# A change to a kernel

A Trainium2 kernel in Tile. Each change is traced through the code before it is run; then its result is given, and at the end why.

## The inputs

From the reference program:

~~~python
D_MODEL = 1024
BATCH = 1
SEQ = 256
DEPTH = 1
HEAD_DIM = 64
ROT_DIM = HEAD_DIM // 4
ROPE_THETA = 500000.0
NORM_EPS = 1e-6
NSA_HEADS = 8
NSA_KV_GROUPS = 2
NSA_GROUP_SIZE = NSA_HEADS // NSA_KV_GROUPS
CMP_BLOCK = 32
CMP_STRIDE = 16
SEL_BLOCK = 64
SEL_TOPN = 16
WINDOW = 512
NSA_Q_CHUNK = 32
MOBA_HEADS = 8
MOBA_BLOCK = 256
MOBA_TOPK = 3
MOBA_Q_CHUNK = 16
D_FF = 4 * D_MODEL
NSA_WIDTH = NSA_HEADS * HEAD_DIM
KV_WIDTH = NSA_KV_GROUPS * HEAD_DIM
MOBA_WIDTH = MOBA_HEADS * HEAD_DIM
OFF_KV = NSA_WIDTH
OFF_GN = OFF_KV + 6 * KV_WIDTH
OFF_M = OFF_GN + 3 * NSA_HEADS
OFF_GM = OFF_M + 3 * MOBA_WIDTH
IN_WIDTH = OFF_GM + 2 * D_MODEL
kernel_name = "hybrid_nsa_moba_gated_block"
_drawn_inputs = setup_inputs
def setup_inputs(seed: int = 0) -> dict:
    key = jax.random.key(seed)
    ks = jax.random.split(key, 17)
    f32 = jnp.float32
    def nrm(k, shape, fan_in):
        return jax.random.normal(k, shape, f32) * (fan_in ** -0.5)
    def gain(k, shape):
        return 1.0 + 0.01 * jax.random.normal(k, shape, f32)
    L = DEPTH
    return {
        "x": jax.random.normal(ks[0], (BATCH, SEQ, D_MODEL), f32),
        "norm1_g": gain(ks[1], (L, D_MODEL)),
        "w_in": nrm(ks[2], (L, D_MODEL, IN_WIDTH), D_MODEL),
        "cmp_pe_k": 0.02 * jax.random.normal(ks[3], (L, CMP_BLOCK, HEAD_DIM), f32),
        "cmp_pe_v": 0.02 * jax.random.normal(ks[4], (L, CMP_BLOCK, HEAD_DIM), f32),
        "cmp_k_w1": nrm(ks[5], (L, CMP_BLOCK * HEAD_DIM, HEAD_DIM), CMP_BLOCK * HEAD_DIM),
        "cmp_k_w2": nrm(ks[6], (L, HEAD_DIM, HEAD_DIM), HEAD_DIM),
        "cmp_v_w1": nrm(ks[7], (L, CMP_BLOCK * HEAD_DIM, HEAD_DIM), CMP_BLOCK * HEAD_DIM),
        "cmp_v_w2": nrm(ks[8], (L, HEAD_DIM, HEAD_DIM), HEAD_DIM),
        "w_up_nsa": nrm(ks[9], (L, NSA_WIDTH, D_MODEL), NSA_WIDTH),
        "w_up_moba": nrm(ks[10], (L, MOBA_WIDTH, D_MODEL), MOBA_WIDTH),
        "w_out": nrm(ks[11], (L, D_MODEL, D_MODEL), D_MODEL),
        "norm2_g": gain(ks[12], (L, D_MODEL)),
        "w_ff1": nrm(ks[13], (L, D_MODEL, D_FF), D_MODEL),
        "w_ff2": nrm(ks[14], (L, D_FF, D_MODEL), D_FF),
        "norm_f_g": gain(ks[15], (D_MODEL,)),
    }
def setup_inputs(seed=0):
    import zlib
    import numpy as np
    out = dict(_drawn_inputs(seed))
    spreads = {}
    factors = {'norm1_g': 8.0, 'cmp_pe_k': 24.138, 'cmp_pe_v': 64.0, 'norm2_g': 32.715, 'norm_f_g': 32.15}
    for name, (base, spread) in spreads.items():
        noise = np.random.default_rng([zlib.crc32(name.encode()), seed]).standard_normal(out[name].shape)
        drawn = base * np.exp(spread * noise) if base else spread * noise
        out[name] = __import__('jax').numpy.asarray(drawn.astype(out[name].dtype))
    for name, factor in factors.items():
        out[name] = (out[name] * factor).astype(out[name].dtype)
    return out
~~~

## The kernel

This version passes the check below.

~~~python
from contextlib import ExitStack
import concourse.bass as bass
import concourse.tile as tile
from concourse import mybir
from concourse._compat import with_exitstack
from concourse.masks import make_identity
F32 = mybir.dt.float32
F32R = mybir.dt.float32r
AF = mybir.ActivationFunctionType
ALU = mybir.AluOpType
AX = mybir.AxisListType.X
NEG = -3.0e38
EPS = 1e-6
NCMP = 15
CHUNKS = (
    [("kva", i, 1536) for i in range(2)]
    + [("kvb", i, 1632) for i in range(2)]
    + [(s, i, 2048) for s in ("q", "qm", "km", "vm") for i in range(2)]
    + [("gm", i, 2048) for i in range(8)]
    + [("upn", i, 2048) for i in range(2)]
    + [("upm", i, 2048) for i in range(2)]
    + [("wout", i, 2048) for i in range(4)]
    + [("ff1", i, 2048) for i in range(16)]
    + [("ff2", i, 2048) for i in range(16)]
)
NCH = len(CHUNKS)
C_KVB, C_Q, C_QM, C_KM, C_VM, C_GM, C_UPN, C_UPM, C_WOUT, C_FF1, C_FF2 = (
    2, 4, 6, 8, 10, 12, 20, 22, 24, 28, 44)
K_MASK, K_COS, K_SIN, K_CMP, K_BDK, K_BDV, K_N = 0, 128, 160, 192, 222, 252, 380
S_G1, S_G2, S_PE, S_W2, S_N = 0, 8, 16, 48, 176
@with_exitstack
def hybrid_layer(ctx: ExitStack, tc: tile.TileContext, xTd, w, w1c, small, const, gf, out):
    nc = tc.nc
    act, dve, pool, pe = nc.scalar, nc.vector, nc.gpsimd, nc.tensor
    PS = bass.MemoryType.PSUM
    wp = ctx.enter_context(tc.tile_pool(name="wp", bufs=3))
    cp = ctx.enter_context(tc.tile_pool(name="cp", bufs=1))
    ps_acc = ctx.enter_context(tc.tile_pool(name="ps_acc", bufs=3, space=PS))
    ps_y = ctx.enter_context(tc.tile_pool(name="ps_y", bufs=1, space=PS))
    at_stack = ExitStack()
    ap_ = at_stack.enter_context(tc.tile_pool(name="att", bufs=1))
    ps_t = at_stack.enter_context(tc.tile_pool(name="ps_t", bufs=2, space=PS))
    ps_s = at_stack.enter_context(tc.tile_pool(name="ps_s", bufs=1, space=PS))
    ctx.enter_context(tc.manual_schedule())
    def acc_tile():
        return ps_acc.tile([128, 512], F32, name="acc")
    def tp_tile():
        return ps_t.tile([128, 512], F32, name="tp")
    raw, hi, lo = {}, {}, {}
    def raw_tile(c):
        raw[c] = wp.tile([128, 2048], F32, name="raw")
    def load_part(c, i, parts):
        sec, j, n = CHUNKS[c]
        a, b = i * n // parts, (i + 1) * n // parts
        nc.sync.dma_start(raw[c][:, a:b], w[sec][j, :, a:b])
    def load(c):
        if c < NCH:
            raw_tile(c)
            load_part(c, 0, 1)
    def split(c, part, parts=2, which=""):
        if c >= NCH:
            return
        n = CHUNKS[c][2]
        if part == 0 and c not in hi:
            hi[c] = wp.tile([128, 2048], F32R, name="whi")
            lo[c] = wp.tile([128, 2048], F32R, name="wlo")
        a, b = part * n // parts, (part + 1) * n // parts
        if which != "l":
            act.activation(hi[c][:, a:b], raw[c][:, a:b], AF.Copy)
        if which != "h":
            dve.tensor_tensor(lo[c][:, a:b], raw[c][:, a:b], hi[c][:, a:b].bitcast(F32),
                              op=ALU.subtract)
    ident = cp.tile([128, 128], F32, name="ident")
    make_identity(nc, ident)
    mhalf = cp.tile([128, 4], F32, name="mhalf")
    pool.memset(mhalf, -0.5)
    ones = cp.tile([128, 2], F32, name="ones")
    pool.memset(ones, 1.0)
    act.activation(mhalf[:, 2:4], mhalf[:, 0:2], AF.Exp)
    warm = ps_y.tile([128, 512], F32, name="yb")
    for _ in range(17):
        pe.transpose(warm[:, 0:128], ident, ident)
    sm = cp.tile([128, S_N], F32, name="sm")
    kc_ = cp.tile([128, K_N], F32, name="kc")
    w1 = ap_.tile([128, 2, 16, 64], F32, name="w1")
    xsq = ap_.tile([128, 8, 256], F32, name="xsq", tag="early")
    xT = cp.tile([128, 8, 256], F32, name="xT")
    raw_tile(0)
    raw_tile(1)
    for k2 in range(4):
        nc.sync.dma_start(xT[:, 2 * k2:2 * k2 + 2, :], xTd[:, 2 * k2:2 * k2 + 2, :])
        if k2 == 0:
            nc.sync.dma_start(sm[:, 0:16], small[:, 0:16])
        for k in (2 * k2, 2 * k2 + 1):
            load_part(k // 4, k % 4, 4)
    load(2)
    nc.sync.dma_start(sm[:, 16:S_N], small[:, 16:S_N])
    nc.sync.dma_start(kc_, const)
    load(3)
    load(4)
    nc.sync.dma_start(w1, w1c)
    g1, g2 = sm[:, S_G1:S_G1 + 8], sm[:, S_G2:S_G2 + 8]
    pe_sb = sm[:, S_PE:S_PE + 32].rearrange("p (s l) -> p s l", s=2)
    w2 = sm[:, S_W2:S_W2 + 128]
    cmask = kc_[:, K_MASK:K_MASK + 128]
    cos = kc_[:, K_COS:K_COS + 32].rearrange("p (t d) -> p t d", t=2)
    sin = kc_[:, K_SIN:K_SIN + 32].rearrange("p (t d) -> p t d", t=2)
    cmpm = kc_[:, K_CMP:K_CMP + 30].rearrange("p (t i) -> p t i", t=2)
    hTh = cp.tile([128, 8, 256], F32R, name="hTh", tag="actH")
    hTl = cp.tile([128, 8, 256], F32R, name="hTl", tag="actL")
    for kt in range(8):
        act.activation(hTh[:, kt, :], xT[:, kt, :], AF.Copy, scale=g1[:, kt:kt + 1])
        dve.scalar_tensor_tensor(hTl[:, kt, :], xT[:, kt, :], g1[:, kt:kt + 1],
                                 hTh[:, kt, :].bitcast(F32), op0=ALU.mult, op1=ALU.subtract)
        split(kt // 4, kt % 4, 4)
    stat = cp.tile([128, 8], F32, name="stat")
    rstd = cp.tile([128, 2], F32, name="rstd")
    for k2 in range(4):
        v = xT[:, 2 * k2:2 * k2 + 2, :]
        pool.tensor_tensor(xsq[:, 2 * k2:2 * k2 + 2, :], v, v, op=ALU.mult)
        if k2:
            pool.tensor_tensor(xsq[:, 0:2, :], xsq[:, 0:2, :], xsq[:, 2 * k2:2 * k2 + 2, :],
                               op=ALU.add)
    def row_norm():
        tp = tp_tile()
        for t in range(2):
            for k in range(2):
                mm(tp[:, 2 * t:2 * t + 2], xsq[:, k, t * 128:(t + 1) * 128], ones, k == 0, k == 1)
        dve.tensor_scalar(stat[:, 0:2], tp[:, 0:4:2], 1.0 / 1024, EPS, op0=ALU.mult, op1=ALU.add)
        pool.tensor_tensor(rstd, stat[:, 0:2], mhalf[:, 0:2], op=ALU.pow)
    ev = []
    def at(pos, f, *a):
        ev.append((pos, f, a))
    def run_slot(mms):
        n = len(mms)
        es = sorted(ev, key=lambda e: e[0])
        ev.clear()
        j = 0
        for i, m in enumerate(mms):
            while j < len(es) and es[j][0] <= i / n:
                es[j][1](*es[j][2])
                j += 1
            m()
        while j < len(es):
            es[j][1](*es[j][2])
            j += 1
    def mm(o, l, r, start, stop):
        pe.matmul(o, l, r, start=start, stop=stop, skip_group_check=True)
    def mm3(o, lh, ll, rh, rl, first, last):
        return [lambda: mm(o, lh, rh, first, False),
                lambda: mm(o, lh, rl, False, False),
                lambda: mm(o, ll, rh, False, last)]
    def xstat(c, n, accs, kts):
        r = []
        h, l = hi[c], lo[c]
        order = [(t, k) for t in range(2) for k in range(4)]
        if c == 0:
            order.sort(key=lambda e: e[1])
        for t, k in order:
            kt = kts[k]
            if True:
                lh, ll = (a[:, kt, t * 128:(t + 1) * 128] for a in (hTh, hTl))
                r += mm3(accs[t][:, :n], lh, ll, h[:, k * n:(k + 1) * n],
                         l[:, k * n:(k + 1) * n], kt == 0, kt == 7)
        return r
    def wstat(o, c, off, nk, ncol, ah, al, ks=None, first=0, last=None):
        r = []
        last = nk - 1 if last is None else last
        for k in (range(nk) if ks is None else ks):
            a = k * ncol + off
            r += mm3(o, hi[c][:, a:a + 128], lo[c][:, a:a + 128], ah[:, k, :], al[:, k, :],
                     k == first, k == last)
        return r
    def split_events(c, hs, ls):
        for i in range(2):
            at(hs[i], split, c + 2, i, 2, "h")
        for i in range(2):
            at(ls[i], split, c + 2, i, 2, "l")
        at(max(ls) + 0.05, load, c + 5)
    def std_events(c):
        split_events(c, (0.0, 0.45), (0.3, 0.46))
    kva = ap_.tile([128, 2, 128], F32, name="kva")
    kcd = ap_.tile([128, 2, 4, 2, 64], F32, name="kcd")
    kvb = ap_.tile([128, 2, 408], F32, name="kvb")
    vm = ap_.tile([128, 2, 512], F32, name="vm")
    tm = {"kva": kva, "kvb": kvb, "vm": vm}
    def evac_tm(sec, t, acc, n):
        if sec == "kva":
            act.activation(kcd[:, t], acc[:, 0:256].rearrange("p (a d) -> p a d", a=4)[:, :, None, :]
                           .to_broadcast([128, 4, 2, 64]), AF.Copy, scale=rstd[:, t:t + 1])
            acc, n = acc[:, 256:384], 128
        act.activation(tm[sec][:, t, :], acc[:, :n], AF.Copy, scale=rstd[:, t:t + 1])
    def rope(z, nh):
        v = z.rearrange("p t (h d) -> p t h d", d=64)
        b = lambda a: a[:, :, None, :].to_broadcast([128, 2, nh, a.shape[-1]])
        ta = ap_.tile([128, 2, 8, 16], F32, name="ropa")[:, :, :nh, :]
        tb = ap_.tile([128, 2, 8, 16], F32, name="ropb")[:, :, :nh, :]
        for t in range(2):
            bb = lambda a: a[:, t, None, :].to_broadcast([128, nh, a.shape[-1]])
            dve.tensor_tensor(ta[:, t], v[:, t, :, 0:16], bb(cos), op=ALU.mult)
            dve.tensor_tensor(tb[:, t, :, 0:8], v[:, t, :, 8:16], bb(sin[:, :, 0:8]), op=ALU.mult)
            dve.tensor_tensor(tb[:, t, :, 8:16], v[:, t, :, 0:8], bb(sin[:, :, 8:16]), op=ALU.mult)
            dve.tensor_tensor(v[:, t, :, 0:16], ta[:, t], tb[:, t], op=ALU.add)
    def transp_heads(src, dst, evac2):
        for i in range(2):
            tp = tp_tile()
            for j in range(2):
                for t in range(2):
                    pe.transpose(tp[:, j * 256 + t * 128:j * 256 + t * 128 + 128],
                                 src[:, t, (2 * i + j) * 128:(2 * i + j + 1) * 128], ident)
            d = dst[:, 2 * i:2 * i + 2, :].rearrange("p a q -> p (a q)")
            if evac2[i] == "a":
                act.activation(d, tp, AF.Copy)
            else:
                dve.tensor_copy(d, tp)
    def transp_k(src, dst):
        tp = tp_tile()
        for t in range(2):
            pe.transpose(tp[:, t * 128:(t + 1) * 128], src[:, t, :], ident)
        act.activation(dst, tp[:, :256], AF.Copy)
    kE = ap_.tile([128, 2, 16, 30], F32, name="kE")
    bdk = ap_.tile([128, 30], F32, name="bdk")
    bdv = ap_.tile([128, 128], F32, name="bdv")
    gl = ap_.tile([128, 4, 30], F32, name="gl")
    gates = ap_.tile([128, 3, 4, 2, 2], F32, name="gates")
    def cmp_gather(s):
        tp = tp_tile()
        for g in range(2):
            for t in range(2):
                pe.transpose(tp[:, g * 256 + t * 128:g * 256 + t * 128 + 128],
                             kcd[:, t, 2 * s + g].rearrange("p a d -> p (a d)"), ident)
        for l2 in range(2):
            p0 = l2 * 64
            v = tp[p0:p0 + 64].rearrange("p (g i l m) -> p g l i m", g=2, l=8, m=2)
            for lh in range(2):
                ls = slice(lh * 8, (lh + 1) * 8)
                o = kE[p0:p0 + 64, s, ls, :].rearrange("p l (g i) -> p g l i", g=2)
                dve.tensor_tensor(
                    o, v[:, :, :, lh:lh + 15, l2],
                    pe_sb[p0:p0 + 64, s, None, ls, None].to_broadcast([64, 2, 8, 15]),
                    op=ALU.add)
    def cmp_mlp1():
        tp = tp_tile()
        for l in range(16):
            for s in range(2):
                mm(tp[s * 64:(s + 1) * 64, 0:30], w1[:, s, l, :], kE[:, s, l, :], l == 0, l == 15)
        act.activation(gl[:, 0], tp[:, 0:30], AF.Copy)
        dve.tensor_tensor(gl[:, 1], gl[:, 0], gl[:, 0], op=ALU.mult)
        dve.tensor_scalar(gl[:, 1], gl[:, 1], 0.044715, 1.0, op0=ALU.mult, op1=ALU.add)
        dve.tensor_tensor(gl[:, 1], gl[:, 1], gl[:, 0], op=ALU.mult)
        act.activation(gl[:, 2], gl[:, 1], AF.Tanh, scale=0.7978845608028654)
        dve.scalar_tensor_tensor(gl[:, 3], gl[:, 2], 1.0, gl[:, 0], op0=ALU.add, op1=ALU.mult)
    def cmp_mlp2():
        tk = tp_tile()
        mm(tk[:, 0:30], w2[0:64, :], gl[0:64, 3, :], True, True)
        dve.tensor_tensor(bdk, tk[:, 0:30], kc_[:, K_BDK:K_BDK + 30], op=ALU.mult)
        tv = tp_tile()
        mm(tv[0:30, 0:128], gl[64:128, 3, :], w2[64:128, :], True, True)
        dve.tensor_tensor(bdv[0:30, :], tv[0:30, 0:128], kc_[0:30, K_BDV:K_BDV + 128],
                          op=ALU.mult)
    def gate_evac():
        for t in range(2):
            g = kvb[:, t, 384:408].rearrange("p (b q h) -> p b q h", b=3, q=4)
            act.activation(gates[:, :, :, t, :], g, AF.Tanh, scale=0.5)
        f = gates.rearrange("p b q t h -> p (b q t h)")
        dve.tensor_scalar(f, f, 1.0, 0.5, op0=ALU.add, op1=ALU.mult)
    qT = ap_.tile([128, 4, 256], F32, name="qT")
    qrT = ap_.tile([128, 4, 256], F32, name="qrT")
    qmT = ap_.tile([128, 4, 256], F32, name="qmT")
    kmT = ap_.tile([128, 4, 256], F32, name="kmT")
    ksT = ap_.tile([128, 256], F32, name="ksT")
    kwT = ap_.tile([128, 256], F32, name="kwT")
    pcs = ap_.tile([128, 4, 2, 2, NCMP], F32, name="pcs")
    pcT = ap_.tile([32, 4, 256], F32, name="pcT")
    st4 = ap_.tile([128, 4, 16], F32, name="st4")
    def cmp_scores():
        tp = tp_tile()
        for p in range(4):
            for t in range(2):
                o = (p * 2 + t) * 30
                mm(tp[:, o:o + 30], qT[:, p, t * 128:(t + 1) * 128], bdk, True, True)
        s4 = tp[:, 0:240].rearrange("p (q t h i) -> p q t h i", q=4, t=2, h=2)
        for t in range(2):
            dve.tensor_tensor(pcs[:, :, t], s4[:, :, t],
                              cmpm[:, t, None, None, :].to_broadcast([128, 4, 2, NCMP]), op=ALU.add)
        s = pcs.rearrange("p q t h i -> p (q t h) i")
        dve.tensor_reduce(st4[:, 0], s, op=ALU.max, axis=AX)
        dve.tensor_scalar(st4[:, 0], st4[:, 0], -1.0e30, None, op0=ALU.max)
        dve.tensor_tensor(s, s, st4[:, 0, :, None].to_broadcast([128, 16, NCMP]), op=ALU.subtract)
        act.activation(s, s, AF.Exp, scale=0.125)
        dve.tensor_reduce(st4[:, 1], s, op=ALU.add, axis=AX)
        dve.tensor_scalar(st4[:, 1], st4[:, 1], 1.0e-30, None, op0=ALU.max)
        dve.reciprocal(st4[:, 2], st4[:, 1])
        dve.tensor_tensor(st4[:, 3], st4[:, 2], gates[:, 0].rearrange("p q t h -> p (q t h)"),
                          op=ALU.mult)
        dve.tensor_tensor(s, s, st4[:, 3, :, None].to_broadcast([128, 16, NCMP]), op=ALU.mult)
    def cmp_probs_t():
        for i in range(2):
            tp = tp_tile()
            for j in range(2):
                for t in range(2):
                    o = j * 256 + t * 128
                    pe.transpose(tp[0:30, o:o + 128],
                                 pcs[:, 2 * i + j, t].rearrange("p h i -> p (h i)"), ident)
            act.activation(pcT[0:30, 2 * i:2 * i + 2, :].rearrange("p a q -> p (a q)"),
                           tp[0:30, :], AF.Copy)
    yTh = {m: ap_.tile([128, 4, 256], F32R, name=f"yTh{m}") for m in "nm"}
    yTl = {m: ap_.tile([128, 4, 256], F32R, name=f"yTl{m}") for m in "nm"}
    UNITS = [("n", p, b) for p in range(4) for b in (1, 2)] + [("m", p, 0) for p in range(4)]
    U = {}
    def u_scores(u):
        kind, p, b = UNITS[u]
        qs = qrT if kind == "n" else qmT
        kk = (ksT if b == 1 else kwT) if kind == "n" else kmT[:, p]
        S = ps_s.tile([128, 2, 512], F32, name="S")
        for q0, a, n in ((128, 128, 256), (0, 0, 128)):
            for j in range(2):
                r = slice(j * 64, (j + 1) * 64)
                mm(S[:, j, a:a + n], qs[r, p, q0:q0 + 128], kk[r, 0:n], True, True)
        d = {"S": S, "P": ap_.tile([128, 2, 384], F32, name="P", bufs=2),
             "st": ap_.tile([128, 4, 4], F32, name="ust", bufs=2)}
        U[u] = d
    def u_max(u):
        S, st = U[u]["S"], U[u]["st"]
        for j in range(2):
            v = S[:, j, :].rearrange("p (a b) -> p a b", a=4)[:, 0:3:2, :]
            dve.tensor_tensor(v, v, cmask[:, None, :].to_broadcast([128, 2, 128]), op=ALU.add)
        dve.tensor_reduce(st[:, 0, 0:2], S[:, :, 0:128], op=ALU.max, axis=AX)
        dve.tensor_reduce(st[:, 0, 2:4], S[:, :, 128:384], op=ALU.max, axis=AX)
        dve.tensor_scalar(st[:, 1], st[:, 0], -0.125, None, op0=ALU.mult)
    def u_exp(u):
        S, st, P = U[u]["S"], U[u]["st"], U[u]["P"]
        for t, a, b in ((0, 0, 128), (1, 128, 384)):
            for j in range(2):
                i = t * 2 + j
                act.activation(P[:, j, a:b], S[:, j, a:b], AF.Exp, scale=0.125,
                               bias=st[:, 1, i:i + 1], accum_out=st[:, 2, i:i + 1])
    def u_norm(u):
        kind, p, b = UNITS[u]
        st, P = U[u]["st"], U[u]["P"]
        dve.tensor_scalar(st[:, 2], st[:, 2], 1.0e-30, None, op0=ALU.max)
        dve.reciprocal(st[:, 3], st[:, 2])
        if kind == "n":
            dve.tensor_tensor(st[:, 3], st[:, 3], gates[:, b, p].rearrange("p t h -> p (t h)"),
                              op=ALU.mult)
        for t, a, c in ((0, 0, 128), (1, 128, 384)):
            for j in range(2):
                i = t * 2 + j
                dve.tensor_scalar(P[:, j, a:c], P[:, j, a:c], st[:, 3, i:i + 1], None,
                                  op0=ALU.mult)
    def u_trans(u):
        P = U[u]["P"]
        PT = ap_.tile([128, 2, 384], F32, name="PT", bufs=2)
        U[u]["PT"] = PT
        for j in range(2):
            tp = tp_tile()
            for src, dst in ((0, 0), (128, 128), (256, 256)):
                pe.transpose(tp[:, dst:dst + 128], P[:, j, src:src + 128], ident)
            if j == 0:
                act.activation(PT[:, j], tp[:, 0:384], AF.Copy)
            else:
                dve.tensor_copy(PT[:, j], tp[:, 0:384])
    ybank = ps_y.tile([128, 512], F32, name="yb").rearrange("p (a q) -> p a q", a=2)
    def u_pv(u):
        kind, p, b = UNITS[u]
        PT = U[u]["PT"]
        y = ybank[:, p % 2]
        first = kind == "m"
        if kind == "n" and b == 1:
            mm(y, bdv[0:30, :], pcT[0:30, p, :], True, False)
        for t, n0 in ((0, 0), (1, 128)):
            for j in range(2):
                if kind == "n":
                    v = kvb[:, t, b * 128 + j * 64:b * 128 + (j + 1) * 64]
                else:
                    v = vm[:, t, (2 * p + j) * 64:(2 * p + j + 1) * 64]
                rhs = PT[:, j, 0:256] if t == 0 else PT[:, j, 256:384]
                mm(y[j * 64:(j + 1) * 64, n0:256], v, rhs, first and t == 0,
                   t == 1 and (kind == "m" or b == 2))
    def u_yevac(u):
        kind, p, b = UNITS[u]
        if kind == "n" and b == 1:
            return
        y = ybank[:, p % 2]
        act.activation(yTh[kind][:, p, :], y, AF.Copy)
        dve.tensor_tensor(yTl[kind][:, p, :], y, yTh[kind][:, p, :].bitcast(F32), op=ALU.subtract)
    def unit_events(s):
        u = s - 8
        if 0 <= u < 12:
            at(0.02, u_scores, u)
            at(0.03, u_max, u)
            at(0.34, u_exp, u)
            at(0.38, u_norm, u)
        if 1 <= u <= 12:
            at(0.25 if u < 12 else 0.1, u_trans, u - 1)
            at(0.8, u_pv, u - 1)
            at(0.9, u_yevac, u - 1)
    groups = [("kva", 0, 384), ("kvb", C_KVB, 408), ("q", C_Q, 512), ("qm", C_QM, 512),
              ("km", C_KM, 512), ("vm", C_VM, 512)]
    for sec, c0, n in groups:
        if sec in ("q", "qm", "km"):
            tm[sec] = ap_.tile([128, 2, 512], F32, name="qtm", bufs=2)
        accs = [acc_tile(), acc_tile()]
        for i in range(2):
            c = c0 + i
            if c == 1:
                split_events(c, (0.6, 0.9), (0.7, 1.1))
                at(0.4, row_norm)
            elif c == 2:
                split_events(c, (0.0, 0.3), (0.5, 0.8))
                at(0.3, cmp_gather, 0)
                at(0.55, cmp_gather, 1)
                at(0.7, rope, kva, 2)
            else:
                std_events(c)
            unit_events(c)
            if c == 3:
                at(0.3, transp_k, kva, ksT)
                at(0.6, cmp_mlp1)
            if c == 4:
                at(0.2, gate_evac)
                at(0.3, rope, kvb[:, :, 0:128], 2)
                at(0.4, cmp_mlp2)
            if c == 5:
                at(0.3, transp_k, kvb[:, :, 0:128], kwT)
            if c == 6:
                at(0.4, transp_heads, tm["q"], qT, "ad")
                at(0.6, rope, tm["q"], 8)
            if c == 7:
                at(0.1, cmp_scores)
                at(0.5, transp_heads, tm["q"], qrT, "ad")
            if c == 8:
                at(0.35, cmp_probs_t)
                at(0.3, rope, tm["qm"], 8)
            if c == 9:
                at(0.25, transp_heads, tm["qm"], qmT, "ad")
            if c == 10:
                at(0.3, rope, tm["km"], 8)
            if c == 11:
                at(0.25, transp_heads, tm["km"], kmT, "ad")
            if i == 1:
                at(0.5, evac_tm, sec, 0, accs[0], n)
                at(1.0, evac_tm, sec, 1, accs[1], n)
            run_slot(xstat(c, n, accs, range(4 * i, 4 * i + 4)))
    sgs = [ap_.tile([128, 8, 256], F32, name="sga", tag="early"),
           ap_.tile([128, 8, 256], F32, name="sgb")]
    rb = ap_.tile([128, 256], F32, name="rb")
    def rstd_rows():
        tp = tp_tile()
        for t in range(2):
            pe.transpose(tp[:, t * 128:(t + 1) * 128], rstd[:, t:t + 1].to_broadcast([128, 128]),
                         ident)
        act.activation(rb, tp[:, 0:256], AF.Copy)
    def gm_evac(i, acc):
        v = sgs[i // 4][:, 2 * (i % 4):2 * (i % 4) + 2, :]
        dve.tensor_tensor(v, acc.rearrange("p (a q) -> p a q", a=2),
                          rb[:, None, :].to_broadcast([128, 2, 256]), op=ALU.mult)
        act.activation(v, v, AF.Tanh, scale=0.5)
    prev = []
    for i in range(8):
        c = C_GM + i
        std_events(c)
        unit_events(c)
        if i == 0:
            at(0.4, rstd_rows)
        for f, a in prev:
            at(0.5, f, *a)
        acc = acc_tile()
        run_slot(wstat(acc[:, 0:256], c, 0, 8, 256, hTh, hTl)
                 + wstat(acc[:, 256:512], c, 128, 8, 256, hTh, hTl))
        prev = [(gm_evac, (i, acc))]
    mxh = cp.tile([128, 8, 256], F32R, name="mxh", tag="actH")
    mxl = cp.tile([128, 8, 256], F32R, name="mxl", tag="actL")
    def upn_evac(m2, acc):
        v = sgs[0][:, 2 * m2:2 * m2 + 2, :].rearrange("p a q -> p (a q)")
        dve.scalar_tensor_tensor(v, v, 1.0, acc, op0=ALU.add, op1=ALU.mult)
    def upm_evac(m2, acc):
        va = sgs[0][:, 2 * m2:2 * m2 + 2, :].rearrange("p a q -> p (a q)")
        vb = sgs[1][:, 2 * m2:2 * m2 + 2, :].rearrange("p a q -> p (a q)")
        h = mxh[:, 2 * m2:2 * m2 + 2, :].rearrange("p a q -> p (a q)")
        l = mxl[:, 2 * m2:2 * m2 + 2, :].rearrange("p a q -> p (a q)")
        dve.scalar_tensor_tensor(vb, vb, 1.0, acc, op0=ALU.add, op1=ALU.mult)
        dve.tensor_tensor(va, va, vb, op=ALU.add)
        act.activation(h, va, AF.Copy, scale=0.5)
        dve.scalar_tensor_tensor(l, va, 0.5, h.bitcast(F32), op0=ALU.mult, op1=ALU.subtract)
    for sec, c0, kind, evac in (("upn", C_UPN, "n", upn_evac), ("upm", C_UPM, "m", upm_evac)):
        for i in range(2):
            c = c0 + i
            lo_pos = (0.1, 0.1) if kind == "n" or i == 0 else (0.6, 0.6)
            split_events(c, (0.0, 0.0), lo_pos)
            unit_events(c)
            for f, a in prev:
                at(0.02, f, *a)
            mms, accs = [], [acc_tile(), acc_tile()]
            for q in range(2):
                for m in range(2):
                    mms += wstat(accs[q][:, m * 256:(m + 1) * 256], c, (2 * q + m) * 128, 4, 512,
                                 yTh[kind], yTl[kind])
            at(0.52, evac, 2 * i, accs[0])
            run_slot(mms)
            prev = [(evac, (2 * i + 1, accs[1]))]
    def two_blocks(c, ah, al, late=8):
        if late < 8:
            outs = [acc_tile()[:, 0:256] for _ in range(2)]
            whole = None
            order = [range(late), range(late, 8)]
        else:
            whole = acc_tile()
            outs = [whole[:, 0:256], whole[:, 256:512]]
            order = [range(8)]
        mms = []
        for ks in order:
            for m in range(2):
                mms += wstat(outs[m], c, m * 128, 8, 256, ah, al, ks=ks, last=7)
        return mms, outs, whole
    x1T = xT
    FB = {}
    def open_ff():
        at_stack.close()
        FB["p"] = ctx.enter_context(tc.tile_pool(name="ff", bufs=1))
        FB["o"] = ctx.enter_context(tc.tile_pool(name="ps_o", bufs=1, space=PS))
        p = FB["p"]
        FB["h2h"] = p.tile([128, 8, 256], F32R, name="h2h")
        FB["h2l"] = p.tile([128, 8, 256], F32R, name="h2l")
        FB["sqh"] = p.tile([128, 32, 256], F32R, name="sqh")
        FB["sql"] = p.tile([128, 32, 256], F32R, name="sql")
        FB["gfb"] = p.tile([128, 1024], F32, name="gfb")
        FB["x1"] = p.tile([128, 2, 1024], F32, name="x1")
        FB["scr"] = p.tile([128, 1024], F32, name="fscr")
        FB["fst"] = p.tile([128, 24], F32, name="fst")
    def wout_evac(i, outs):
        for m in range(2):
            k = 2 * i + m
            dve.tensor_tensor(x1T[:, k, :], xT[:, k, :], outs[m], op=ALU.add)
            act.activation(FB["h2h"][:, k, :], x1T[:, k, :], AF.Copy, scale=g2[:, k:k + 1])
            dve.scalar_tensor_tensor(FB["h2l"][:, k, :], x1T[:, k, :], g2[:, k:k + 1],
                                     FB["h2h"][:, k, :].bitcast(F32), op0=ALU.mult,
                                     op1=ALU.subtract)
    for i in range(4):
        c = C_WOUT + i
        split_events(c, (0.0, 0.1), (0.3, 0.3))
        for f, a in prev:
            at(0.02, f, *a)
        if i == 1:
            at(0.01, open_ff)
            at(0.9, lambda: act.dma_start(FB["gfb"], gf[None, :].to_broadcast([128, 1024])))
        mms, outs, _ = two_blocks(c, mxh, mxl, 6 if i == 0 else 8)
        run_slot(mms)
        prev = [(wout_evac, (i, outs))]
    def ff1_evac(i, outs, whole):
        r = FB["p"].tile([128, 2, 256], F32, name="ur", bufs=2)
        rf = r.rearrange("p a q -> p (a q)")
        h, l = (FB[n][:, 2 * i:2 * i + 2, :].rearrange("p a q -> p (a q)") for n in ("sqh", "sql"))
        if whole is None:
            for m in range(2):
                act.activation(r[:, m], outs[m], AF.Relu)
        else:
            act.activation(rf, whole, AF.Relu)
        dve.tensor_tensor(rf, rf, rf, op=ALU.mult)
        act.activation(h, rf, AF.Copy)
        dve.tensor_tensor(l, rf, h.bitcast(F32), op=ALU.subtract)
    def x1_rows(k2):
        yb = ps_y.tile([128, 512], F32, name="yb")
        v = yb.rearrange("p (t d) -> p t d", t=2)
        for t in range(2):
            for m in range(2):
                pe.transpose(v[:, t, m * 128:(m + 1) * 128],
                             x1T[:, 2 * k2 + m, t * 128:(t + 1) * 128], ident)
        act.activation(FB["x1"][:, :, k2 * 256:(k2 + 1) * 256], v, AF.Copy)
    def rstd2():
        fst = FB["fst"]
        for t in range(2):
            act.activation(FB["scr"], FB["x1"][:, t, :], AF.Square, accum_out=fst[:, t:t + 1])
        dve.tensor_scalar(fst[:, 2:4], fst[:, 0:2], 1.0 / 1024, EPS, op0=ALU.mult, op1=ALU.add)
        dve.reciprocal(fst[:, 4:6], fst[:, 2:4])
    for i in range(16):
        c = C_FF1 + i
        std_events(c)
        for f, a in prev:
            at(0.02, f, *a)
        if 2 <= i < 6:
            at(0.3, x1_rows, i - 2)
        if i == 7:
            at(0.3, rstd2)
        mms, outs, whole = two_blocks(c, FB["h2h"], FB["h2l"], 6 if i == 0 else 8)
        run_slot(mms)
        prev = [(ff1_evac, (i, outs, whole))]
    ops = [[FB["o"].tile([128, 512], F32, name=f"o{t}{n}") for n in range(2)] for t in range(2)]
    fst, x1, scr = FB["fst"], FB["x1"], FB["scr"]
    xo = FB["p"].tile([128, 2, 1024], F32, name="xo")
    def ff2_mms(i, t, n):
        c = C_FF2 + i
        r = []
        for k in range(2):
            kt = 2 * i + k
            lh, ll = (FB[a][:, kt, t * 128:(t + 1) * 128] for a in ("sqh", "sql"))
            a = k * 1024 + n * 512
            r += mm3(ops[t][n], lh, ll, hi[c][:, a:a + 512], lo[c][:, a:a + 512],
                     kt == 0, kt == 31)
        return r
    def final(t, n):
        s = slice(n * 512, (n + 1) * 512)
        v = xo[:, t, s]
        st = fst[:, 8 + 4 * t:12 + 4 * t]
        dve.scalar_tensor_tensor(v, ops[t][n], fst[:, 4 + t:5 + t], x1[:, t, s],
                                 op0=ALU.mult, op1=ALU.add)
        act.activation(scr[:, s], v, AF.Square, scale=1.0 / 32, accum_out=st[:, n:n + 1])
        dve.tensor_tensor(v, v, FB["gfb"][:, s], op=ALU.mult)
        if n == 0:
            dve.tensor_scalar(st[:, 2:3], st[:, 0:1], EPS, None, op0=ALU.add)
            return
        dve.tensor_tensor(st[:, 3:4], st[:, 1:2], st[:, 2:3], op=ALU.add)
        pool.tensor_tensor(st[:, 3:4], st[:, 3:4], mhalf[:, 0:1], op=ALU.pow)
        rows = out[t * 128:(t + 1) * 128, :]
        act.activation(xo[:, t, 0:512], xo[:, t, 0:512], AF.Copy, scale=st[:, 3:4])
        nc.scalar.dma_start(rows[:, 0:512], xo[:, t, 0:512])
        dve.tensor_scalar(v, v, st[:, 3:4], None, op0=ALU.mult)
        nc.sync.dma_start(rows[:, s], v)
    for i in range(15):
        std_events(C_FF2 + i)
        for f, a in prev:
            at(0.02, f, *a)
        prev = []
        if i < 14:
            run_slot([m for t in range(2) for n in range(2) for m in ff2_mms(i, t, n)])
        else:
            for k, (t, n) in enumerate(((0, 0), (0, 1), (1, 0))):
                at(0.25 * k + 0.26, final, t, n)
            run_slot([m for t in range(2) for n in range(2)
                      for m in ff2_mms(14, t, n) + ff2_mms(15, t, n)])
    final(1, 1)
def _blocks(a, rows, cols):
    R, C = a.shape
    a = a.reshape(R // rows, rows // 128, 128, C // cols, cols)
    a = a.transpose(3, 0, 2, 1, 4)
    return a.reshape(-1, 128, rows // 128 * cols)
def _layout(np, inp):
    f = np.float32
    win = np.asarray(inp["w_in"])[0]
    c = np.ascontiguousarray
    kv = win[:, 512:1280].reshape(1024, 6, 128)
    gn = win[:, 1280:1304].reshape(1024, 2, 4, 3).transpose(0, 3, 2, 1).reshape(1024, 24)
    q = win[:, 0:512].reshape(1024, 2, 4, 64).transpose(0, 2, 1, 3).reshape(1024, 512)
    m = win[:, 1304:2840].reshape(1024, 3, 512)
    gm = win[:, 2840:]
    upn = np.asarray(inp["w_up_nsa"])[0].reshape(2, 4, 64, 1024).transpose(1, 0, 2, 3)
    d = {
        "kva": _blocks(np.concatenate([kv[:, 0], kv[:, 1], kv[:, 2]], 1), 512, 384),
        "kvb": _blocks(np.concatenate([kv[:, 4], kv[:, 3], kv[:, 5], gn], 1), 512, 408),
        "q": _blocks(q, 512, 512),
        "qm": _blocks(m[:, 0], 512, 512),
        "km": _blocks(m[:, 1], 512, 512),
        "vm": _blocks(m[:, 2], 512, 512),
        "gm": _blocks(gm, 1024, 256),
        "upn": _blocks(upn.reshape(512, 1024), 512, 512),
        "upm": _blocks(np.asarray(inp["w_up_moba"])[0], 512, 512),
        "wout": _blocks(np.asarray(inp["w_out"])[0], 1024, 256),
        "ff1": _blocks(np.asarray(inp["w_ff1"])[0], 1024, 256),
        "ff2": _blocks(np.asarray(inp["w_ff2"])[0], 256, 1024),
    }
    w1 = np.stack([np.asarray(inp[n])[0].reshape(16, 128, 64).transpose(1, 0, 2)
                   for n in ("cmp_k_w1", "cmp_v_w1")], 1)
    cols = [np.asarray(inp[n])[0].reshape(8, 128).T for n in ("norm1_g", "norm2_g")]
    cols += [np.asarray(inp[n])[0].reshape(16, 128).T for n in ("cmp_pe_k", "cmp_pe_v")]
    w2 = np.concatenate([np.asarray(inp[n])[0] for n in ("cmp_k_w2", "cmp_v_w2")], 0)
    cols += [w2, w2]
    small = np.concatenate(cols, 1)
    t = np.arange(256)
    inv = (500000.0 ** (-np.arange(0, 16, 2) / 16.0)).astype(f)
    ang = (t.astype(f)[:, None] * inv[None, :]).astype(np.float64)
    cos, sin = np.cos(ang).astype(f), np.sin(ang).astype(f)
    rows = lambda a: a.reshape(2, 128, -1).transpose(1, 0, 2).reshape(128, -1)
    r = np.arange(128)
    con = np.zeros((128, K_N), f)
    con[:, K_MASK:K_MASK + 128] = np.where(r[None, :] <= r[:, None], 0.0, NEG)
    con[:, K_COS:K_COS + 32] = rows(np.concatenate([cos, cos], 1))
    con[:, K_SIN:K_SIN + 32] = rows(np.concatenate([-sin, sin], 1))
    end = np.arange(NCMP) * 16 + 31
    con[:, K_CMP:K_CMP + 30] = rows(np.where(end[None, :] <= t[:, None], 0.0, NEG).astype(f))
    con[:, K_BDK:K_BDK + 30] = 0.5 * (r[:, None] // 64 == np.arange(30)[None, :] // 15)
    con[:30, K_BDV:K_BDV + 128] = 0.5 * (np.arange(30)[:, None] // 15 == r[None, :] // 64)
    return ({k: c(v) for k, v in d.items()}, c(w1), c(small), con,
            c(np.asarray(inp["norm_f_g"])),
            c(np.asarray(inp["x"])[0].T.reshape(8, 128, 256).transpose(1, 0, 2)))
def kernel(**inputs):
    import numpy as np
    import concourse.bacc as bacc
    from concourse.bass_utils import run_bass_kernel_spmd
    nc = bacc.Bacc("TRN2", target_bir_lowering=False, num_devices=1)
    w, w1, small, con, gf, xT = _layout(np, inputs)
    arrays = {}
    def ext(name, a):
        arrays[f"in_{name}_dram"] = a
        return nc.dram_tensor(f"in_{name}_dram", a.shape, F32, kind="ExternalInput").ap()
    aps = {k: ext(k, v) for k, v in w.items()}
    args = [ext("xT", xT), aps, ext("w1", w1), ext("small", small), ext("const", con), ext("gf", gf)]
    out = nc.dram_tensor("out_0_dram", (256, 1024), F32, kind="ExternalOutput").ap()
    with tile.TileContext(nc) as tc:
        hybrid_layer(tc, *args, out)
    r = run_bass_kernel_spmd(nc, [arrays], core_ids=[0])
    return r.results[0]["out_0_dram"].reshape(1, 256, 1024)
~~~

## The check

Each version is built for the chip and then run in the instruction-level simulator with its race detector on. The run must end, and the outputs must be finite and agree with the reference within bounds. A version can fail by a data race, a semaphore race, a deadlock, NaN or inf, wrong values, a read of memory that it has not written, or a refusal by the build. The simulator fills memory that was never written with NaN and refuses most reads of bytes that still belong to an earlier tile. Tile gives a tile its slot at its first write; tiles of one tag take their slots in the order in which the code first writes them, while other ready work may be reordered; a deadlock over slots is found when the kernel is built.

## Change 1, to the kernel above

~~~diff
--- before.py
+++ after.py
@@ -118,14 +118,14 @@
     for k2 in range(4):
         v = xT[:, 2 * k2:2 * k2 + 2, :]
         pool.tensor_tensor(xsq[:, 2 * k2:2 * k2 + 2, :], v, v, op=ALU.mult)
-        if k2:
-            pool.tensor_tensor(xsq[:, 0:2, :], xsq[:, 0:2, :], xsq[:, 2 * k2:2 * k2 + 2, :],
-                               op=ALU.add)
+        if k2 == 1:
+            pool.tensor_tensor(xsq[:, 0:2, :], xsq[:, 0:2, :], xsq[:, 2:4, :], op=ALU.add)
+    dve.tensor_tensor(xsq[:, 4:6, :], xsq[:, 4:6, :], xsq[:, 6:8, :], op=ALU.add)
     def row_norm():
         tp = tp_tile()
         for t in range(2):
-            for k in range(2):
-                mm(tp[:, 2 * t:2 * t + 2], xsq[:, k, t * 128:(t + 1) * 128], ones, k == 0, k == 1)
+            for k in (0, 1, 4, 5):
+                mm(tp[:, 2 * t:2 * t + 2], xsq[:, k, t * 128:(t + 1) * 128], ones, k == 0, k == 5)
         dve.tensor_scalar(stat[:, 0:2], tp[:, 0:4:2], 1.0 / 1024, EPS, op0=ALU.mult, op1=ALU.add)
         pool.tensor_tensor(rstd, stat[:, 0:2], mhalf[:, 0:2], op=ALU.pow)
     ev = []
@@ -403,9 +403,15 @@
         accs = [acc_tile(), acc_tile()]
         for i in range(2):
             c = c0 + i
-            if c == 1:
-                split_events(c, (0.6, 0.9), (0.7, 1.1))
-                at(0.4, row_norm)
+            if c == 0:
+                at(0.6, load, 5)
+            elif c == 1:
+                at(0.75, row_norm)
+                for k in range(4):
+                    at(0.76, split, 2, k, 4)
+                for k in range(4):
+                    at(1.1, split, 3, k, 4)
+                at(1.2, load, 6)
             elif c == 2:
                 split_events(c, (0.0, 0.3), (0.5, 0.8))
                 at(0.3, cmp_gather, 0)
~~~

### Trace

1. The hunks, in order.
 - Square loop: the fold of `xsq` tiles on `pool` is now only for k2 == 1 (columns 2:4 into 0:2). A new `dve.tensor_tensor` folds 6:8 into 4:6. SBUF tile `xsq`, tag "early".
 - `row_norm`: k runs over (0, 1, 4, 5), start at k == 0 and stop at k == 5. One "tp" PSUM bank, then `stat` and `rstd`.
 - Group loop: c == 0 loses `std_events(0)` and gets `at(0.6, load, 5)`. c == 1 gets `row_norm` at 0.75 (was 0.4), four quarter splits of chunk 2 at 0.76, four quarter splits of chunk 3 at 1.1, and `load` of 6 at 1.2. Tags "raw", "whi" and "wlo", three slots each.

2. The new sum of squares. After the loop, k2 = 0 wrote tiles 0:2, k2 = 1 wrote 2:4 and folded them in, k2 = 2 wrote 4:6, and k2 = 3 wrote 6:8. The DVE add then forms 4+6 and 5+7. Is any of the eight tiles lost or counted twice? Tiles 0 and 1 hold 0+2 and 1+3, tiles 4 and 5 hold 4+6 and 5+7, and matmuls over 0, 1, 4, 5 take each once. The total is right apart from rounding order.

3. Legality of that add. Both inputs are fp32 SBUF tensors that start at partition 0, so no two start quadrants differ. Shape is [128, 2, 256] on all three operands. The output equals the first input exactly rather than partly overlapping it, and `tensor_tensor` has no 2-port mode. The writers are on Pool and the reader on DVE, and Tile tracks that dependency through the tile's accesses.

4. PSUM flags in `row_norm`. For t = 0 the columns 0:2 get start, add, add, add; then t = 1 starts columns 2:4 in the same bank. Can the second start spoil the first group? The Trainium skill's PSUM page says that a first matmul clears bits, not data, over the bank. Group t = 0 has already issued its fourth matmul, and no later matmul adds to it. Its data stay, and `tp[:, 0:4:2]` reads columns 0 and 2.

5. Raw slots, with `bufs=3`. Chunks 0, 1, 2 take the three slots; 3 follows 0 and 4 follows 1, both already loaded ahead of the splits in the code. Chunk 5 follows 2. Its DMA is now emitted at 0.6 of chunk 0, while the splits that read `raw[2]` come at 0.76 of chunk 1. Does the sync queue hold something those splits need behind `load(5)`? `load(2)` is ahead of it, and `hi[2]` and `lo[2]` take a third slot that is unused. The splits need no later sync DMA, so they can run and release `raw[2]`. The same shape occurs at the start: `load(3)` precedes `split(0, ...)` in code order, and that release also comes from other engines. No cycle follows.

6. Chunks 3 and 6. At 1.1 of chunk 1 the four splits write `hi[3]`, which reuses the slot of `hi[0]`; every matmul of chunk 0 has been emitted by then. `load(6)` at 1.2 takes the slot of `raw[3]`, after its four splits. Tag order of first writes is 5, then 6, then 7 from chunk 2's events.

7. Quarter splits. Chunks 2 and 3 hold 1632 columns, so the parts are 0:408, 408:816, 816:1224 and 1224:1632. Part 0 creates `hi` and `lo`; parts 1 to 3 find them. All of `hi[2]` is written before `xstat(2, ...)` is built, so no column of it is left unwritten.

8. Order of events inside chunk 1. `at` appends and `run_slot` sorts by position with `es = sorted(ev, key=lambda e: e[0])`. For i == 1 the loop still adds `at(0.5, evac_tm, sec, 0, accs[0], n)` and `at(1.0, evac_tm, sec, 1, accs[1], n)`. The full sorted list is therefore:
 - 0.5 `evac_tm("kva", 0)`
 - 0.75 `row_norm`
 - 0.76 four splits of 2
 - 1.0 `evac_tm("kva", 1)`
 - 1.1 four splits of 3
 - 1.2 `load(6)`

9. Trips by number. `xstat(1, ...)` has 2 × 4 × 3 = 24 matmuls. At i = 12, i / n = 0.5, and the first evacuation is emitted after the twelve matmuls of t = 0, so `accs[0]` is complete. At i = 18, i / n = 0.75, and `row_norm` is emitted. At i = 19, 19/24 = 0.79, the splits follow.

10. What does the evacuation at i = 12 read? `act.activation(kcd[:, t], ..., AF.Copy, scale=rstd[:, t:t + 1])` and `act.activation(tm[sec][:, t, :], acc[:, :n], AF.Copy, scale=rstd[:, t:t + 1])`, with t = 0, both take `rstd[:, 0:1]` as the per-partition scale. Does any line write `rstd` earlier? Its tile call is `rstd = cp.tile([128, 2], F32, name="rstd")`, which writes nothing. The only writer in the kernel is `pool.tensor_tensor(rstd, stat[:, 0:2], mhalf[:, 0:2], op=ALU.pow)` inside `row_norm`, and `row_norm` is called only through the event at 0.75. Before the change it stood at 0.4, that is, at i = 10, ahead of the evacuation at i = 12.

11. Could dependency tracking turn the order round? Tile records dependencies in the order of the code. The ACT read at i = 12 precedes the Pool write emitted at i = 18, so the edge between them makes the write wait for the read. It cannot make the read wait for a later write. The two reads of `rstd[:, 0:1]` then fall on bytes that no instruction has written, on every schedule.

12. The consequence downstream. `kcd[:, 0]` and `kva[:, 0, :]` would be products with that scale, and `cmp_gather`, `rope` and `transp_k` read them. The evacuation of t = 1 at 1.0 comes after `row_norm` and reads a valid value. Later sections read `rstd` after it too.

13. Weighing. The regrouped sum, the bank flags, the early `load(5)` and the quarter splits all close. The moved `row_norm` does not: the first evacuation of "kva" reads `rstd` 6 matmuls before its only producer is emitted. That is certain, and it is met before any output exists. The expected failure is a read of memory never written; a refusal at build time, since `rstd` has no slot before its first write, is a lesser possibility.

Verdict before the run: it reads memory that it has not written, or goes out of bounds (chance of passing: 2 in 100).

### Result

The version read memory that it had not written, or went out of bounds.

~~~text
RuntimeError: Attempt to read data for sbuf tensor rstd_174 (id: 26) accessed memory that's uninitialized
~~~

## Trying a fix

Steps 10 and 11 found this fault. The message names `rstd_174`, the tile `rstd`; the `evac_tm` event for "kva" at 0.5 reads it before `row_norm` at 0.75 writes it. The repair has to place that producer ahead of 0.5; moving it, not the evacuation, leaves the shared evacuation line alone.

~~~diff
--- before.py
+++ after.py
@@ -407,5 +407,5 @@
                 at(0.6, load, 5)
             elif c == 1:
-                at(0.75, row_norm)
+                at(0.49, row_norm)
                 for k in range(4):
                     at(0.76, split, 2, k, 4)
~~~

Position 0.49 falls between 11/24 and 12/24, so `row_norm` is emitted at i = 12, and the sort puts it ahead of the 0.5 evacuation. Both columns of `rstd` are then written first. It is still later than the original 0.4. The PE queue meets its matmuls sooner, but their squares and the DVE add were all emitted before the group loop, so no cycle arises. A fault hidden in the early `load(5)` or the late splits is the remaining risk, and a small one. Chance of passing: 93 in 100.

The patched version passed the check.

The run confirms that `row_norm` at 0.49 supplies `rstd` in time; the patched version was not run on a chip. The patch cures the fault and adds no order beyond the need. It gives up six of the eight matmuls by which the change delayed `row_norm`: it now stands before matmul 12, not 18, against 10 at first. Emitting the t = 0 evacuation after 0.75 would keep the full delay. No run tested the other hunks alone.

## Why change 1 failed

The deciding rule is how Tile tracks accesses, and both runs agree with it: a recorded dependency follows code order, so an earlier read never waits for a later write. In the first kernel, the position 0.4 protected these lines, because it put `row_norm` ahead of the evacuation. By the code, a chip would be harmed too: it would scale the t = 0 rows of `kcd` and `kva` by leftover SBUF bytes (not run).

The trace in hindsight. The forecast was right, and by the real cause. Steps 8 to 11 decided it, and they hold. Recounted, the old position 0.4 falls at 10, and 1632 / 4 is 408. The result shows that the build accepts a read of `rstd` before its first write, which step 13 had left open as a lesser possibility. The patched version keeps the regrouped sum, the early `load(5)` and the quarter splits of steps 2 to 7, and it passed with them together; the run singles out none of them.

To carry over. When an event that produces a shared per-row value is moved to a later position in a slot, list every event of that slot in sorted order and check that each reader of the value is still emitted after its only writer.
